# A change to a kernel

A Trainium2 kernel in Tile for eight cores. Each change is traced through the code before it is run; then its result is given, and at the end why.

## The inputs

From the reference program:

~~~python
D_MODEL = 1024
BATCH = 1
SEQ = 256
DEPTH = 2
ATT_HEADS = 8
ATT_HEAD_DIM = 64
ATT_WIDTH = ATT_HEADS * ATT_HEAD_DIM
MOBA_BLOCK = 256
MOBA_TOPK = 3
MOBA_Q_CHUNK = 32
RET_HEADS = 4
RET_HEAD_DIM = 128
RET_WIDTH = RET_HEADS * RET_HEAD_DIM
RET_CHUNK = 128
ROPE_BASE = 10000.0
IN_PROJ_WIDTH = 3 * ATT_WIDTH + 4 * RET_WIDTH
D_FF = 2816
N_EXPERTS = 8
TOP_K = 2
EXPERT_D_FF = 2816
MOE_GROUP = 128
EPS = 1e-6
kernel_name = "hymba_moba_retnet_moe_adaln"
_drawn_inputs = setup_float32
def setup_float32(seed: int = 0) -> dict:
    key = jax.random.key(0)
    ks = jax.random.split(key, 20)
    n_dense = (DEPTH + 1) // 2
    n_moe = DEPTH // 2
    D = D_MODEL
    def nrm(k, shape, scale):
        return jax.random.normal(k, shape, jnp.float32) * scale
    return {
        "x": nrm(ks[0], (BATCH, SEQ, D), 1.0),
        "c": nrm(ks[1], (BATCH, D), 1.0),
        "norm_mix_g": 1.0 + nrm(ks[2], (DEPTH, D), 0.05),
        "norm_ffn_g": 1.0 + nrm(ks[3], (DEPTH, D), 0.05),
        "ada_w": nrm(ks[4], (DEPTH, D, 6 * D), 0.5 * D ** -0.5),
        "ada_b": nrm(ks[5], (DEPTH, 6 * D), 0.02),
        "w_in": nrm(ks[6], (DEPTH, D, IN_PROJ_WIDTH), D ** -0.5),
        "w_out": nrm(ks[7], (DEPTH, ATT_WIDTH + RET_WIDTH, D), (ATT_WIDTH + RET_WIDTH) ** -0.5),
        "att_out_g": 1.0 + nrm(ks[8], (DEPTH, ATT_WIDTH), 0.05),
        "ret_out_g": 1.0 + nrm(ks[9], (DEPTH, RET_WIDTH), 0.05),
        "ffn_w_gate": nrm(ks[10], (n_dense, D, D_FF), D ** -0.5),
        "ffn_w_up": nrm(ks[11], (n_dense, D, D_FF), D ** -0.5),
        "ffn_w_down": nrm(ks[12], (n_dense, D_FF, D), D_FF ** -0.5),
        "router_w": nrm(ks[13], (n_moe, D, N_EXPERTS), D ** -0.5),
        "moe_w_gate": nrm(ks[14], (n_moe, N_EXPERTS, D, EXPERT_D_FF), D ** -0.5),
        "moe_w_up": nrm(ks[15], (n_moe, N_EXPERTS, D, EXPERT_D_FF), D ** -0.5),
        "moe_w_down": nrm(ks[16], (n_moe, N_EXPERTS, EXPERT_D_FF, D), EXPERT_D_FF ** -0.5),
        "final_norm_g": 1.0 + nrm(ks[17], (D,), 0.05),
    }
def setup_float32(seed=0):
    import zlib
    import numpy as np
    out = dict(_drawn_inputs(seed))
    spreads = {}
    factors = {'ret_out_g': 3.415, 'att_out_g': 3.289, 'norm_ffn_g': 3.251}
    for name, (base, spread) in spreads.items():
        noise = np.random.default_rng([zlib.crc32(name.encode()), seed]).standard_normal(out[name].shape)
        drawn = base * np.exp(spread * noise) if base else spread * noise
        out[name] = __import__('jax').numpy.asarray(drawn.astype(out[name].dtype))
    for name, factor in factors.items():
        out[name] = (out[name] * factor).astype(out[name].dtype)
    return out
def setup_inputs():
    return {k: jnp.asarray(v).astype(jnp.bfloat16) for k, v in setup_float32(0).items()}
~~~

## The kernel

This version passes the check below. Parts that the changes do not touch are left out, as marked.

~~~python
import contextlib
import ml_dtypes
import numpy as np
import concourse.bass as bass
import concourse.tile as tile
from concourse import mybir
BF = mybir.dt.bfloat16
F32 = mybir.dt.float32
U32 = mybir.dt.uint32
ALU = mybir.AluOpType
ACT = mybir.ActivationFunctionType
AX = mybir.AxisListType
# ... lines 13 to 20 stand in the diff
        "c": (None, ALL),
        "ada_w": (None, ALL, None),
        "att_out_g": (None, ALL),
        "ret_out_g": (None, ALL),
        "ffn_w_gate": (None, None, ALL),
        "ffn_w_up": (None, None, ALL),
        "ffn_w_down": (None, ALL, None),
# ... lines 28 to 31 left out
def _consts():
    bf = ml_dtypes.bfloat16
    p = np.arange(128)
    ident = np.eye(128)
    rot = np.zeros((128, 128))
    for d in range(64):
        rot[d + 64, d] = -1.0
        rot[d, d + 64] = 1.0
    ustrict = (p[:, None] < p[None, :]).astype(np.float64)
    uincl = (p[:, None] <= p[None, :]).astype(np.float64)
    ones = np.ones((128, 128))
    mean1024 = ones / 1024.0
    blk = np.zeros((128, 128))
    blk[:64, :64] = 1.0 / 512.0
    blk[64:, 64:] = 1.0 / 128.0
    cmask = np.where(p[None, :] <= p[:, None], 0.0, -1e30)
    freq = 10000.0 ** (-np.arange(64, dtype=np.float64) / 64)
# ... lines 49 to 57 stand in the diff
    for r in range(8):
        for t in range(2):
            diff = (128 * t + p[None, :]) - p[:, None]
# ... lines 61 to 67 stand in the diff
    nc = tc.nc
    out = outs[0]
    first_np, mats_np, dec_np, fcon_np = _consts()
    first_d = nc.inline_tensor(first_np, name="c_first")
    mats_d = nc.inline_tensor(mats_np, name="c_mats")
    dec_d = nc.inline_tensor(dec_np, name="c_dec")
    fcon_d = nc.inline_tensor(fcon_np, name="c_fcon")
    V, S, T, P = nc.vector, nc.scalar, nc.tensor, nc.gpsimd
    ld = nc.sync.dma_start
    ENG = mybir.EngineType
    pid = nc.sync.partition_id()
    half = pid >> 1
    with contextlib.ExitStack() as es:
        cp = es.enter_context(tc.tile_pool(name="cp", bufs=1))
        wp = es.enter_context(tc.tile_pool(name="wp", bufs=1))
        pp = es.enter_context(tc.psum_pool(name="pp", bufs=8))
        es1 = es.enter_context(contextlib.ExitStack())
        tp = es1.enter_context(tc.tile_pool(name="tp", bufs=1))
# ... lines 86 to 91 left out
        def ps(dt=F32, w=512):
            return pp.tile([128, w if dt == F32 else 1024], dt, tag="ps", name="ps")
        queue = []
        def release(inst, n):
            last = None
            for _ in range(n):
                if not queue:
                    return
                d = queue.pop(0)()
                if inst is not None:
                    dep(d, inst, mybir.DependencyClass.Sync)
                if last is not None:
                    after(d, last)
                last = d
        gu = cp.tile([128, 16, 8, 352], BF, name="gu")
        wd = cp.tile([128, 8, 3, 1024], BF, name="wd")
        FT = (0, 128, 224)
        for e in (7, 0, 1, 2, 3, 4, 5, 6):
            P.memset(wd[0:32, e, 2, :], 0.0)
        guf = gu[:].rearrange("p e k c -> p e (k c)")
        ada = [[guf[:, 15 - 3 * l - j, 0:2048] for j in range(3)] for l in range(2)]
        fg, fu = gu[:, 9], gu[:, 8]
        fd = wd[:, 7]
        rows = cp.tile([128, 128], BF, name="rows")
# ... lines 116 to 122 stand in the diff
        SEGS = [("qr", 128, 1536, 2), ("kr", 128, 2048, 2), ("qa", 64, 0, 1), ("ka", 64, 512, 1),
                ("ga", 64, 3072, 1), ("va", 64, 1024, 1), ("vr", 64, 2560, 1)]
        def add_w_in(l):
            w = wp.tile([128, 8, 576], BF, tag="w_in", name="w_in")
            wdr = ins["w_in"][l].rearrange("(k p) c -> p k c", p=128)
            o = 0
            for nm, n, base, kind in SEGS:
                off = (half * 128 if kind == 2 else pid * 64) + base
                queue.append(lambda o=o, n=n, off=off: ld(out=w[:, :, o:o + n], in_=wdr[:, :, bass.ds(off, n)]))
                o += n
            return w
        def add_w_out(l):
            w = wp.tile([128, 8, 1024], BF, tag="w_out", name="w_out")
            for h in range(2):
                for q in range(2):
                    queue.append(lambda h=h, q=q: ld(
                        out=w[64 * h:64 * h + 64, 4 * q:4 * q + 4],
                        in_=ins["w_out"][l, 512 * h + 256 * q:512 * h + 256 * q + 256, :].rearrange("(r p) c -> p r c", p=64)))
            return w
        def add_expert(dst_g, dst_u, dst_d, g, u, d):
            queue.append(lambda: ld(out=dst_g, in_=g.rearrange("(k p) c -> p k c", p=128)))
            queue.append(lambda: ld(out=dst_u, in_=u.rearrange("(k p) c -> p k c", p=128)))
            queue.append(lambda: ld(out=dst_d[:, 0:2, :], in_=d[0:256, :].rearrange("(k p) c -> p k c", p=128)))
            queue.append(lambda: ld(out=dst_d[32:128, 2, :], in_=d[256:352, :]))
        def add_ada(l, j):
            queue.append(lambda: ld(out=ada[l][j], in_=ins["ada_w"][l, :, 2048 * j:2048 * j + 2048]))
        crow = cp.tile([1, 128], BF, name="crow")
        ld(out=crow[:], in_=ins["c"][0:1, :])
        add_ada(0, 0)
        release(None, 1)
# ... lines 153 to 158 left out
        queue.append(lambda: ld(out=mats[:], in_=mats_d[:, :]))
        queue.append(lambda: ld(out=dec[:], in_=dec_d[bass.ds(pid, 1), :, :].rearrange("a p c -> (a p) c")))
        queue.append(lambda: ld(out=rows2[0:8, :], in_=ins["final_norm_g"].rearrange("(k p) -> k p", p=128)))
        for l in range(2):
            for a, nm in ((0, "att_out_g"), (64, "ret_out_g")):
                queue.append(lambda l=l, a=a, nm=nm: ld(out=rows2[8 + l:9 + l, a:a + 64], in_=ins[nm][l:l + 1, :]))
# ... lines 165 to 168 left out
        queue.append(lambda: ld(out=fcon[:], in_=fcon_d[:, :]))
        queue.append(lambda: ld(out=wr[:], in_=ins["router_w"][0].rearrange("(k p) e -> p k e", p=128)))
        for j in range(3):
            add_ada(1, j)
        ident = first[:, 0:128]
        mean1024 = first[:, 128:256]
        rot = mats[:, 0:128]
        cos = mats[:, 128:384]
        sin = mats[:, 384:640]
        cmask = mats[:, 640:768]
# ... lines 179 to 188 stand in the diff
        cvec = cp.tile([128, 1], F32, name="cvec")
        V.tensor_copy(cvec[:], pt[:, 0:1])
        th = tp.tile([128, 1], F32, name="th")
        thi = S.activation(th[:], cvec[:], ACT.Tanh, scale=0.5)
        cs = cp.tile([128, 1], BF, name="cs")
        cs2 = tp.tile([128, 1], F32, name="cs2")
        V.scalar_tensor_tensor(cs2[:], th[:], 1.0, cvec[:], op0=ALU.add, op1=ALU.mult)
        V.tensor_scalar(cs[:], cs2[:], 0.5, None, op0=ALU.mult)
        pt = ps(BF)
        T.transpose(pt[:, 0:128], rows[:, :], ident)
        vec = cp.tile([128, 128], F32, name="vec")
        V.tensor_copy(vec[:], pt[:, 0:128])
        vec2 = cp.tile([128, 10], F32, name="vec2")
        fing = vec2[:, 0:8]
        gh = cp.tile([128, 2], F32, name="gh")
        def gains_in():
            pt = ps(BF)
            T.transpose(pt[:, 0:10], rows2[0:10, :], ident[0:10, 0:10])
            V.tensor_copy(vec2[:], pt[:, 0:10])
            V.tensor_copy(gh[0:64], vec2[0:64, 8:10])
            V.tensor_scalar(gh[64:128], vec2[64:128, 8:10], 0.5, None, op0=ALU.mult)
        def mod_part(l, j0, j1):
            pm = ps()
# ... lines 212 to 215 left out
        mod = cp.tile([128, 2, 48], F32, name="mod")
        modf = mod[:].rearrange("p l j -> p (l j)")
        scl = cp.tile([128, 4, 8], F32, name="scl")
        def exchanges(*items):
            with tc.collective(replica_groups=G8, shared_outs=[i[0] for i in items], sems=len(items)) as cc:
                incs = [cc.remote_dma_broadcast_einops(d, s_, remote_sem=r, **kw)
                        for (d, s_, kw), r in zip(items, cc.sems)]
                for (d, s_, kw), r, inc in zip(items, cc.sems, incs):
                    cc.wait_inc(r, inc, acquire=[d])
        def exchange(dst, src, **kw):
            exchanges((dst, src, kw))
        GATHER = dict(repeat="R p f -> S p R f")
        A2A = dict(rearrange="R p S f -> S p R f")
        def make_scale(l, i):
            g = vec[:, (96 if i == 0 else 112) + 8 * l:(96 if i == 0 else 112) + 8 * l + 8]
            V.scalar_tensor_tensor(scl[:, 2 * l + i, :], mod[:, l, 24 * i + 8:24 * i + 16], 1.0, g,
                                   op0=ALU.add, op1=ALU.mult)
        class Mod:
# ... lines 234 to 239 left out
            def part(self):
                pm = mod_part(self.l, self.j0, self.j1)
                self.inst = V.tensor_copy(self.a[:], pm[:, 0:self.n])
            def item(self):
                return (self.r[:], self.a[:], GATHER)
            def finish(self):
                m = modf[:, self.o:self.o + self.n]
                V.tensor_reduce(m, self.r[:].rearrange("p r j -> p j r"), axis=AX.X, op=ALU.add)
                V.tensor_tensor(m, m, vec[:, self.o:self.o + self.n], op=ALU.add)
        m00, m01, m1 = Mod(0, 0, 16), Mod(0, 16, 48), Mod(1, 0, 48)
        m00.part()
        exchanges(m00.item())
        release(m00.inst, 2)
        m00.finish()
        make_scale(0, 0)
        xT = cp.tile([128, 8, 32], F32, name="xT")
        pt = ps(BF)
        for k in range(8):
            T.transpose(pt[:, 32 * k:32 * k + 32], xs[:, 128 * k:128 * k + 128], ident[0:32, 0:32])
        V.tensor_copy(xT[:].rearrange("p k t -> p (k t)"), pt[:, 0:256])
        def bc(ap):
            return ap.unsqueeze(2).to_broadcast([128, 8, 32])
        def bk(ap):
            return ap.unsqueeze(1).to_broadcast([ap.shape[0], 8, 32])
        epst = cp.tile([128, 1], F32, name="epst")
        V.memset(epst[:], EPS)
        one = cp.tile([128, 1], F32, name="one")
        V.memset(one[:], 1.0)
        table = [None]
        def ln_table(*prev):
            i = S.add_instruction(mybir.InstLoadActFuncSet(
                name=nc.get_next_instruction_name(), engine=ENG.Activation, ins=[], outs=[], act_func_set_id=6))
# ... lines 272 to 274 left out
        def rsqrt(o, i, eps):
            after(S.activation(o, i, ACT.Ln, bias=eps), table[0])
            return S.activation(o, o, ACT.Exp, scale=-0.5)
        def use_tanh(prev):
            d = tp.tile([128, 1], F32, tag="dummy", name="dummy")
            after(S.activation(d[:], one[:], ACT.Tanh), prev)
        ln_table(thi)
        def rstd_of_x():
            sq = tp.tile([128, 8, 32], BF, tag="sq", name="sq")
            V.tensor_tensor(sq[:], xT[:], xT[:], op=ALU.mult)
            pr = ps()
            for k in range(8):
                T.matmul(pr[:, 0:32], lhsT=mean1024, rhs=sq[:, k, :], start=k == 0, stop=k == 7)
            rs = tp.tile([128, 32], F32, tag="rs", name="rs", bufs=2)
            return rs, rsqrt(rs[:], pr[:, 0:32], epst[:])
        def norm_own(l, i, f32=False):
            xa = tp.tile([128, 8, 32], F32, tag="xa", name="xa")
            P.tensor_tensor(xa[:], xT[:], bc(scl[:, 2 * l + i, :]), op=ALU.mult)
            rs, e = rstd_of_x()
            use_tanh(e)
            V.tensor_tensor(xa[:], xa[:], bk(rs[:]), op=ALU.mult)
            ho = tp.tile([128, 8, 32], BF, tag="ho", name="ho")
            if f32:
                V.tensor_tensor(xa[:], xa[:], bc(mod[:, l, 24 * i:24 * i + 8]), op=ALU.add)
                return xa, V.tensor_copy(ho[:], xa[:]), ho
            return xa, V.tensor_tensor(ho[:], xa[:], bc(mod[:, l, 24 * i:24 * i + 8]), op=ALU.add), ho
        def norm_gather(l, i, n):
            _, inst, ho = norm_own(l, i)
            hT = tp.tile([128, 8, 8, 32], BF, tag="hT", name="hT")
            exchanges(*[(hT[:, 4 * h:4 * h + 4], ho[:, 4 * h:4 * h + 4, :], dict(repeat="R p k t -> S p k R t"))
                        for h in range(2)])
            release(inst, n)
            return hT
        def mixer(l, w_in, w_out, n1, n2, extra=None):
            hT = norm_gather(l, 0, n1)
            pq, pqk, pgv = [ps(), ps()], ps(), ps()
            for h in range(2):
                for o, n, dst in ((0, 128, pq[0]), (128, 128, pq[1]), (256, 128, pqk)):
                    for k in range(4 * h, 4 * h + 4):
                        T.matmul(dst[:, 0:256], lhsT=w_in[:, k, o:o + n], rhs=hT[:, k, :, :], start=k == 0, stop=k == 7)
            qs = tp.tile([128, 2, 256], BF, tag="qs", name="qs")
            for t in range(2):
                S.copy(qs[:, t, :], pq[t][:, 0:256])
            prot = ps()
            for t in range(2):
                T.matmul(prot[:, 256 * t:256 * t + 256], lhsT=rot, rhs=qs[:, t, :], start=True, stop=True)
            qa = tp.tile([64, 256], BF, tag="qa", name="qa")
            ka = tp.tile([64, 256], BF, tag="ka", name="ka")
            S.activation(qa[:], pqk[0:64, 0:256], ACT.Copy, scale=0.125)
            V.tensor_copy(ka[:], pqk[64:128, 0:256])
            pss = [ps(), ps()]
            T.matmul(pss[0][:, 0:128], lhsT=ident, rhs=cmask, start=True, stop=False)
            T.matmul(pss[0][:, 0:128], lhsT=qa[:, 0:128], rhs=ka[:, 0:128], start=False, stop=True)
            T.matmul(pss[1][:, 128:256], lhsT=ident, rhs=cmask, start=True, stop=False)
            T.matmul(pss[1][:, 0:128], lhsT=qa[:, 128:256], rhs=ka[:, 0:128], start=False, stop=False)
            T.matmul(pss[1][:, 128:256], lhsT=qa[:, 128:256], rhs=ka[:, 128:256], start=False, stop=True)
            for k in range(8):
                T.matmul(pgv[64:128, 0:256], lhsT=w_in[:, k, 384:448], rhs=hT[:, k, :, :],
                         start=k == 0, stop=k == 7)
            for j in range(2):
                for k in range(8):
                    T.matmul(pgv[:, 256 + 128 * j:384 + 128 * j], lhsT=hT[:, k, 4 * j:4 * j + 4, :],
                             rhs=w_in[:, k, 448:576], start=k == 0, stop=k == 7)
# ... lines 338 to 340 left out
            t1 = tp.tile([128, 2, 256], BF, tag="t1", name="t1")
            V.tensor_tensor(t1[:], qs[:], cos.unsqueeze(1).to_broadcast([128, 2, 256]), op=ALU.mult)
            t2 = tp.tile([128, 2, 256], BF, tag="t2", name="t2")
            V.tensor_tensor(t2[:], prot[:].rearrange("p (a t) -> p a t", a=2),
                            sin.unsqueeze(1).to_broadcast([128, 2, 256]), op=ALU.mult)
            qr = tp.tile([128, 2, 256], BF, tag="qr", name="qr")
            V.tensor_tensor(qr[:], t1[:], t2[:], op=ALU.add)
# ... lines 348 to 351 left out
            for qt, (a, b) in enumerate(((0, 128), (128, 384))):
                V.tensor_reduce(nm[:, qt:qt + 1], pss[qt][:, 0:b - a], axis=AX.X, op=ALU.max, negate=True)
                ei = S.activation(pe[:, a:b], pss[qt][:, 0:b - a], ACT.Exp, bias=nm[:, qt:qt + 1], accum_out=sm[:, qt:qt + 1])
            ptp = ps(BF)
            for qt, (a, b) in enumerate(((0, 128), (128, 384))):
                V.reciprocal(ri[:, qt:qt + 1], sm[:, qt:qt + 1])
                V.tensor_scalar(pe[:, a:b], pe[:, a:b], ri[:, qt:qt + 1], None, op0=ALU.mult)
                for c in range(a, b, 128):
                    T.transpose(ptp[:, c:c + 128], pe[:, c:c + 128], ident)
            prs = ps()
# ... lines 362 to 364 left out
            V.tensor_tensor(sT[:], prs[:, 0:384], dec[:], op=ALU.mult)
            va = tp.tile([128, 256], BF, tag="va", name="va")
            S.copy(va[:], pgv[:, 256:512])
            pay = tp.tile([128, 8, 2, 32], BF, tag="pay", name="pay")
            tg = tp.tile([128, 256], F32, tag="tg", name="tg")
            ti = S.activation(tg[64:128, :], pgv[64:128, 0:256], ACT.Tanh, scale=0.5)
            V.scalar_tensor_tensor(tg[64:128, :], tg[64:128, :], 1.0, pgv[64:128, 0:256], op0=ALU.add, op1=ALU.mult)
            P.tensor_scalar(pay[64:128, :, 1, :], tg[64:128, :].rearrange("p (s t) -> p s t", t=32),
                            gains[64:128, :], None, op0=ALU.mult)
            P.tensor_copy(pay[0:64, :, 1, :], gains[0:64, :].unsqueeze(2).to_broadcast([64, 8, 32]))
            pT = tp.tile([128, 384], BF, tag="pT", name="pT")
            S.copy(pT[:], ptp[:, 0:384])
            ln_table(ei, ti)
            po = ps()
            for src, c0, p0 in ((sT, 64, 64), (pT, 0, 0)):
                T.matmul(po[p0:p0 + 64, 0:256], lhsT=va[:, c0:c0 + 64], rhs=src[:, 0:256], start=True, stop=False)
                T.matmul(po[p0:p0 + 64, 128:256], lhsT=va[:, 128 + c0:128 + c0 + 64], rhs=src[:, 256:384],
# ... lines 382 to 384 left out
            S.copy(pay[64:128, :, 0, :], po[64:128, 0:256].rearrange("p (s t) -> p s t", t=32))
            i2 = V.tensor_copy(pay[0:64, :, 0, :], po[0:64, 0:256].rearrange("p (s t) -> p s t", t=32))
            ot = tp.tile([128, 8, 2, 32], BF, tag="ot", name="ot")
            item = (ot[:].rearrange("p r a t -> p r (a t)"), pay[:].rearrange("p s a t -> p s (a t)"), A2A)
            if extra:
                exchanges(extra.item(), item)
                release(i2, n2)
                extra.finish()
            else:
                exchanges(item)
                release(i2, n2)
            sq = tp.tile([128, 8, 32], BF, tag="sq", name="sq")
            V.tensor_tensor(sq[:], ot[:, :, 0, :], ot[:, :, 0, :], op=ALU.mult)
            og = tp.tile([128, 8, 32], F32, tag="og", name="og")
            P.tensor_tensor(og[:], ot[:, :, 0, :], ot[:, :, 1, :], op=ALU.mult)
            pa = ps()
            for r in range(8):
                T.matmul(pa[0:64, 0:32], lhsT=blk[:, 0:64], rhs=sq[:, r, :], start=r == 0, stop=r == 7)
            pr = ps()
            for a in range(2):
                T.matmul(pr[64:128, 0:128], lhsT=blk[:, 64:128],
# ... lines 406 to 409 left out
            on = tp.tile([128, 8, 32], BF, tag="on", name="on")
            V.tensor_tensor(on[0:64], og[0:64], rs[0:64, 0, :].unsqueeze(1).to_broadcast([64, 8, 32]), op=ALU.mult)
            V.tensor_tensor(on[64:128].rearrange("p (h a) t -> p h a t", a=2),
                            og[64:128].rearrange("p (h a) t -> p h a t", a=2),
                            rs[64:128].unsqueeze(2).to_broadcast([64, 4, 2, 32]), op=ALU.mult)
            po = ps()
            for m in range(8):
                for r in range(8):
                    T.matmul(po[:, 32 * m:32 * m + 32], lhsT=w_out[:, r, 128 * m:128 * m + 128], rhs=on[:, r, :],
                             start=r == 0, stop=r == 7)
            add_residual(po, mod[:, l, 16:24])
        def add_residual(po, g):
            tmp = tp.tile([128, 8, 32], F32, tag="res", name="res")
            V.tensor_tensor(tmp[:], po[:, 0:256].rearrange("p (k t) -> p k t", t=32), bc(g), op=ALU.mult)
            V.tensor_tensor(xT[:], xT[:], tmp[:], op=ALU.add)
# ... lines 425 to 431 stand in the diff
            for pj, w in ((pgt, fg), (put, fu)):
                for k in range(8):
                    T.matmul(pj[:, 0:256], lhsT=w[:, k, FT[f]:FT[f] + 128], rhs=hT[:, k, :, :],
                             start=k == 0, stop=k == 7)
            t1 = tp.tile([128, 256], F32, tag="tg", name="sg")
            i1 = S.activation(t1[:], pgt[:, 0:256], ACT.Tanh, scale=0.5)
            V.scalar_tensor_tensor(t1[:], t1[:], 1.0, pgt[:, 0:256], op0=ALU.add, op1=ALU.mult)
            V.scalar_tensor_tensor(act[:, f, :], t1[:], 0.5, put[:, 0:256], op0=ALU.mult, op1=ALU.mult)
        ln_table(i1)
        pay = tp.tile([128, 2, 8, 4, 32], BF, name="rpay")
        rec = tp.tile([128, 2, 8, 128], BF, tag="hT", name="rrec")
        for m in range(8):
            pd = ps()
            for f in range(3):
                T.matmul(pd[:, 0:256], lhsT=fd[:, f, 128 * m:128 * m + 128], rhs=act[:, f, :],
                         start=f == 0, stop=f == 2)
            cpy = S.copy if m % 2 else V.tensor_copy
            i2 = cpy(pay[:, m // 4, :, m % 4, :], pd[:, 0:256].rearrange("p (s t) -> p s t", t=32))
        m1.part()
        exchanges(*[(rec[:, h], pay[:, h].rearrange("p s m t -> p s (m t)"), A2A) for h in range(2)], m1.item())
        w_out1 = add_w_out(1)
# ... lines 453 to 459 stand in the diff
                T.matmul(po[:, 128 * h:128 * h + 128], lhsT=ident, rhs=rec[:, h, r, :], start=r == 0, stop=r == 7)
        m1.finish()
        make_scale(1, 0)
        make_scale(1, 1)
        add_residual(po, mod[:, 0, 40:48])
        mixer(1, w_in1, w_out1, 7, 4)
        es1.close()
        tp = es.enter_context(tc.tile_pool(name="tm", bufs=1))
        wr32 = tp.tile([128, 8, 8], F32, name="wr32")
        P.tensor_copy(wr32[:], wr[:])
        xa, inst, ho = norm_own(1, 1, True)
        plg = ps()
# ... lines 472 to 482 stand in the diff
        htok = tp.tile([128, 2, 128], BF, name="htok")
        S.copy(htok[:].rearrange("p j f -> p (j f)"), pt[:, 0:256])
        plt = ps()
        for j in range(2):
            T.transpose(plt[:, 8 * j:8 * j + 8], lga[:, 4 * j:4 * j + 4, :], identf[0:8, 0:8])
        lg = tp.tile([128, 2, 8], F32, name="lg")
        V.tensor_copy(lg[:].rearrange("p j e -> p (j e)"), plt[:, 0:16])
# ... lines 490 to 496 left out
        def b8(ap):
            return ap.unsqueeze(2).to_broadcast([128, 2, 8])
        i8 = iota8.unsqueeze(1).to_broadcast([128, 2, 8])
        sel = [tp.tile([128, 2, 8], F32, name=f"sel{i}") for i in range(2)]
        for i in range(2):
            V.tensor_tensor(sel[i][:], i8, b8(mif[:, :, i]), op=ALU.is_equal)
        mskb = tp.tile([128, 2, 8], BF, name="mskb")
        V.tensor_tensor(mskb[:], sel[0][:], sel[1][:], op=ALU.add)
        ppos = ps()
        T.matmul(ppos[:, 0:8], lhsT=ustr, rhs=mskb[:, 0, :], start=True, stop=True)
        T.matmul(ppos[:, 8:16], lhsT=ustr, rhs=mskb[:, 1, :], start=True, stop=False)
        T.matmul(ppos[:, 8:16], lhsT=ones, rhs=mskb[:, 0, :], start=False, stop=True)
        for j in range(2):
            T.matmul(ppos[0:8, 16:17], lhsT=mskb[:, j, :], rhs=ones[:, 0:1], start=j == 0, stop=j == 1)
# ... lines 511 to 605 stand in the diff
            ee = tp.tile([128, 2], F32, name="ee")
            S.activation(ee[:], dd[:], ACT.Exp)
            V.tensor_scalar(dd[:], ee[:], 1.0, None, op0=ALU.add)
            V.reciprocal(wts[:, :, 0], dd[:])
            V.tensor_tensor(wts[:, :, 1], ee[:], wts[:, :, 0], op=ALU.mult)
            wsel = tp.tile([128, 2, 8], F32, name="wsel")
            wse2 = tp.tile([128, 2, 8], F32, name="wse2")
            V.tensor_tensor(wsel[:], sel[0][:], b8(wts[:, :, 0]), op=ALU.mult)
# ... lines 614 to 677 stand in the diff
        fr = tp.tile([128, 8, 32], BF, name="fr")
        exchanges((fr[:], fo[:].rearrange("p (s t) -> p s t", t=32), A2A))
        tmp = tp.tile([128, 8, 32], F32, tag="res", name="res")
        V.tensor_tensor(tmp[:], fr[:], bc(mod[:, 1, 40:48]), op=ALU.mult)
        V.tensor_tensor(xT[:], xT[:], tmp[:], op=ALU.add)
        xa = tp.tile([128, 8, 32], F32, tag="xa", name="xa")
        P.tensor_tensor(xa[:], xT[:], bc(fing), op=ALU.mult)
        rs, _ = rstd_of_x()
        ho = tp.tile([128, 8, 32], BF, tag="ho", name="ho")
        V.tensor_tensor(ho[:], xa[:], bk(rs[:]), op=ALU.mult)
        pt = ps(BF)
        for k in range(8):
            q = 32 * (k // 2)
            T.transpose(pt[q:q + 32, 128 * (k % 2):128 * (k % 2) + 128], ho[:, k, :], ident)
        om = tp.tile([128, 256], BF, name="om")
        V.tensor_copy(om[:], pt[:, 0:256])
        oa = tp.tile([128, 8, 256], BF, tag="big", name="oa")
        exchange(oa[:], om[:], **GATHER)
# ... lines 696 to 698 left out
~~~

## The check

Each version is built for the chip and then run in the instruction-level simulator with its race detector on. The run must end, and the outputs must be finite and agree with the reference within bounds. A version can fail by a data race, a semaphore race, a deadlock, NaN or inf, wrong values, a read of memory that it has not written, or a refusal by the build. The simulator fills memory that was never written with NaN and refuses most reads of bytes that still belong to an earlier tile. Tile gives a tile its slot at its first write; tiles of one tag take their slots in the order in which the code first writes them, while other ready work may be reordered; a deadlock over slots is found when the kernel is built.

## Change 1, to the kernel above

~~~diff
--- before.py
+++ after.py
@@ -13,8 +13,8 @@
 ALL = ("core_a", "core_b", "hbm")
 G8 = [list(range(8))]
 EPS = 1e-6
-OV = 448
-NF = OV + 8
+OV = 256
+NF = OV + 12
 def input_shard_spec():
     return {
         "x": (None, ALL, None),
@@ -49,9 +49,9 @@
     ang = np.arange(256)[None, :] * freq[:, None]
     cos = np.concatenate([np.cos(ang)] * 2, 0)
     sin = np.concatenate([np.sin(ang)] * 2, 0)
-    iota64 = np.broadcast_to(np.arange(1.0, 65.0), (128, 64))
+    iota128 = np.broadcast_to(np.arange(1.0, 129.0), (128, 128))
     first = np.concatenate([ident, mean1024], 1).astype(bf)
-    mats = np.concatenate([rot, cos, sin, cmask, blk, ustrict, ones, iota64,
+    mats = np.concatenate([rot, cos, sin, cmask, blk, ustrict, ones, iota128,
                            ustrict[:, 0:8], uincl[:, 0:8]], 1).astype(bf)
     lg = np.log(1.0 - 2.0 ** (-5.0 - np.arange(4)))
     dec = np.zeros((8, 128, 256))
@@ -61,7 +61,7 @@
             dec[r, :, 128 * t:128 * t + 128] = np.where(
                 diff >= 0, np.exp(np.maximum(diff, 0) * lg[r // 2]), 0.0) * 128 ** -0.5
     dec = np.concatenate([dec, dec[:, :, 0:128]], 2).astype(bf)
-    row = np.concatenate([np.arange(OV), np.arange(8)]).astype(np.float32)
+    row = np.concatenate([np.arange(OV), np.arange(8), np.arange(4)]).astype(np.float32)
     fcon = np.concatenate([np.broadcast_to(row, (128, row.size)), np.eye(128)], 1).astype(np.float32)
     return first, mats, dec, np.ascontiguousarray(fcon)
 def kernel(tc, ins, outs):
@@ -116,7 +116,7 @@
         rows2 = cp.tile([16, 128], BF, name="rows2")
         xs = tp.tile([32, 1024], BF, name="xs")
         first = cp.tile([128, 256], BF, name="first")
-        mats = cp.tile([128, 1232], BF, name="mats")
+        mats = cp.tile([128, 1296], BF, name="mats")
         dec = cp.tile([128, 384], BF, name="dec")
         fcon = cp.tile([128, NF + 128], F32, name="fcon")
         wr = cp.tile([128, 8, 8], BF, name="wr")
@@ -179,10 +179,11 @@
         blk = mats[:, 768:896]
         ustr = mats[:, 896:1024]
         ones = mats[:, 1024:1152]
-        iota64 = mats[:, 1152:1216]
-        cum8 = mats[0:8, 1216:1232]
+        iota128 = mats[:, 1152:1280]
+        cum8 = mats[0:8, 1280:1296]
         iotaov = fcon[:, 0:OV]
         iota8 = fcon[:, OV:OV + 8]
+        iota4 = fcon[:, OV + 8:OV + 12]
         identf = fcon[:, NF:NF + 128]
         pt = ps(BF)
         T.transpose(pt[:, 0:1], crow[:], ident[0:1, 0:1])
@@ -425,7 +426,7 @@
         mixer(0, w_in0, w_out0, 18, 6, m01)
         make_scale(0, 1)
         w_in1 = add_w_in(1)
-        hT = norm_gather(0, 1, 9)
+        hT = norm_gather(0, 1, 7)
         act = tp.tile([128, 3, 256], BF, name="fact")
         for f in range(3):
             pgt, put = ps(), ps()
@@ -453,7 +454,7 @@
         for e in range(8):
             add_expert(gu[:, 2 * e], gu[:, 2 * e + 1], wd[:, e],
                        ins["moe_w_gate"][0, e], ins["moe_w_up"][0, e], ins["moe_w_down"][0, e])
-        release(i2, 3)
+        release(i2, 5)
         po = ps()
         for h in range(2):
             for r in range(8):
@@ -472,11 +473,11 @@
         for k in range(8):
             T.matmul(plg[0:8, 0:32], lhsT=wr32[:, k, :], rhs=xa[:, k, :], start=k == 0, stop=k == 7)
         lgo = tp.tile([8, 32], F32, name="lgo")
-        V.tensor_copy(lgo[:], plg[0:8, 0:32])
+        inst = V.tensor_copy(lgo[:], plg[0:8, 0:32])
         lga = tp.tile([8, 8, 32], F32, name="lga")
         hf = tp.tile([128, 8, 32], BF, name="hf")
-        exchanges((lga[:], lgo[:], GATHER), (hf[:], ho[:], A2A))
-        release(inst, 3)
+        exchanges((hf[:], ho[:], A2A), (lga[:], lgo[:], GATHER))
+        release(inst, 4)
         pt = ps(BF)
         for j in range(2):
             T.transpose(pt[:, 128 * j:128 * j + 128], hf[:, 4 * j:4 * j + 4, :], ident)
@@ -511,95 +512,65 @@
         posm = tp.tile([128, 2, 8], BF, name="posm")
         V.scalar_tensor_tensor(posm[:].rearrange("p j e -> p (j e)"), ppos[:, 0:16], 1.0,
                                mskb[:].rearrange("p j e -> p (j e)"), op0=ALU.add, op1=ALU.mult)
-        G = tp.tile([128, 2, 8, 64], BF, name="G")
-        hso = tp.tile([128, 512], BF, name="hso")
-        pgat = ps()
-        for a, b in ((0, 2), (2, 4), (4, 8)):
+        G = tp.tile([128, 2, 8, 128], BF, tag="G", name="G")
+        hso = tp.tile([128, 1024], BF, name="hso")
+        pieces = ((0, 1), (1, 2), (2, 4), (4, 8))
+        for a, b in pieces:
             n = b - a
             for j in range(2):
-                V.tensor_tensor(G[:, j, a:b], iota64.unsqueeze(1).to_broadcast([128, n, 64]),
-                                posm[:, j, a:b].unsqueeze(2).to_broadcast([128, n, 64]), op=ALU.is_equal)
+                V.tensor_tensor(G[:, j, a:b], iota128.unsqueeze(1).to_broadcast([128, n, 128]),
+                                posm[:, j, a:b].unsqueeze(2).to_broadcast([128, n, 128]), op=ALU.is_equal)
+            pgat = ps()
             for j in range(2):
-                T.matmul(pgat[:, 64 * a:64 * b], lhsT=htok[:, j, :], rhs=G[:, j, a:b], start=j == 0, stop=j == 1)
-            i1 = S.copy(hso[:, 64 * a:64 * b], pgat[:, 64 * a:64 * b])
+                T.matmul(pgat[:, 0:128 * n], lhsT=htok[:, j, :], rhs=G[:, j, a:b], start=j == 0, stop=j == 1)
+            i1 = S.copy(hso[:, 128 * a:128 * b], pgat[:, 0:128 * n])
         hs = wp.tile([128, 8, 1024], BF, tag="w_out", name="hs")
-        exchanges(*[(hs[:, :, OV + a:OV + b], hso[:, a:b], GATHER) for a, b in ((0, 128), (128, 256), (256, 512))])
+        exchanges(*[(hs[:, :, 128 * a:128 * b], hso[:, 128 * a:128 * b], GATHER) for a, b in pieces])
         release(i1, 4)
-        cnt = tp.tile([8, 1], F32, name="cnt")
-        V.tensor_copy(cnt[:], ppos[0:8, 16:17])
-        nov = tp.tile([8, 2], F32, name="nov")
-        V.tensor_scalar(nov[:, 0:1], cnt[:], 64.0, None, op0=ALU.is_gt)
-        V.scalar_tensor_tensor(nov[:, 1:2], cnt[:], 128.0, nov[:, 0:1], op0=ALU.is_gt, op1=ALU.add)
-        V.scalar_tensor_tensor(nov[:, 0:1], cnt[:], 192.0, nov[:, 1:2], op0=ALU.is_gt, op1=ALU.add)
-        novr = tp.tile([8, 128], BF, name="novr")
-        V.tensor_copy(novr[:], nov[:, 0:1].to_broadcast([8, 128]))
-        pcum = ps()
-        T.matmul(pcum[:, 0:16], lhsT=novr[:], rhs=cum8, start=True, stop=True)
-        ovb = tp.tile([128, 16], F32, name="ovb")
-        V.tensor_copy(ovb[:], pcum[:, 0:16])
-        tbl = tp.tile([1, 16], mybir.dt.int32, name="tbl")
-        V.tensor_tensor(tbl[:, 0:8], ovb[0:1, 8:16], ovb[0:1, 0:8], op=ALU.subtract)
-        V.tensor_scalar(tbl[:, 8:16], ovb[0:1, 0:8], 64.0, None, op0=ALU.mult)
-        ovs = tp.tile([128, 2, 8], F32, name="ovs")
-        V.scalar_tensor_tensor(ovs[:], ovb[:, 0:8].unsqueeze(1).to_broadcast([128, 2, 8]), 64.0, posm[:],
-                               op0=ALU.mult, op1=ALU.add)
-        big = tp.tile([128, 2, 8], F32, name="big")
-        V.scalar_tensor_tensor(ovs[:], posm[:], 64.5, ovs[:], op0=ALU.is_gt, op1=ALU.mult)
-        slot = tp.tile([128, 2, 2], F32, name="slot")
-        for i in range(2):
-            V.tensor_tensor(big[:], ovs[:], sel[i][:], op=ALU.mult)
-            V.tensor_reduce(slot[:, :, i], big[:], axis=AX.X, op=ALU.add)
-        V.tensor_scalar(slot[:], slot[:], -65.0, None, op0=ALU.add)
-        GO = tp.tile([128, 2, OV], BF, name="GO")
-        GW = tp.tile([128, 2, OV], BF, name="GW")
-        for j in range(2):
-            V.tensor_scalar(GO[:, j, :], iotaov, slot[:, j, 0:1], None, op0=ALU.is_equal)
-            V.scalar_tensor_tensor(GO[:, j, :], iotaov, slot[:, j, 1:2], GO[:, j, :], op0=ALU.is_equal, op1=ALU.add)
-        pgo = ps()
-        for j in range(2):
-            T.matmul(pgo[:, 0:OV], lhsT=htok[:, j, :], rhs=GO[:, j, :], start=j == 0, stop=j == 1)
+        acc = ps()
+        gwT = tp.tile([128, 8, 256], BF, tag="big", name="gwT")
+        gwO = tp.tile([128, 2, 256], BF, name="gwO")
         hoo = tp.tile([128, OV], BF, name="hoo")
-        S.copy(hoo[:], pgo[:, 0:OV])
-        exchanges((hs[:, :, 0:OV], hoo[:], GATHER))
-        acc = ps()
-        started = [False]
-        def expert_block(e, rhs, dst):
-            pgu = ps()
-            t1 = tp.tile([128, 192], F32, tag="et", name="et", bufs=2)
-            ac = tp.tile([128, 3, 64], BF, tag="ea", name="ea", bufs=2)
+        tbl = tp.tile([1, 8], mybir.dt.int32, name="tbl")
+        opt = wp.tile([128, 8, 576], BF, tag="w_in", name="opt")
+        hov, opay = opt[:, :, 0:256], opt[:, :, 256:512]
+        def expert_block(e):
+            ac = tp.tile([128, 3, 128], BF, tag="ea", name="ea", bufs=2)
             for f in range(3):
-                a, b = 64 * f, 64 * f + 64
+                pgu = ps()
                 for w in range(2):
                     for k in range(8):
-                        T.matmul(pgu[:, 192 * w + a:192 * w + b], lhsT=gu[:, 2 * e + w, k, FT[f]:FT[f] + 128],
-                                 rhs=rhs(k), start=k == 0, stop=k == 7)
-                S.activation(t1[:, a:b], pgu[:, a:b], ACT.Tanh, scale=0.5)
-                V.scalar_tensor_tensor(t1[:, a:b], t1[:, a:b], 1.0, pgu[:, a:b], op0=ALU.add, op1=ALU.mult)
-                V.scalar_tensor_tensor(ac[:, f, :], t1[:, a:b], 0.5, pgu[:, 192 + a:192 + b],
-                                       op0=ALU.mult, op1=ALU.mult)
-            pd = ps()
+                        T.matmul(pgu[:, 128 * w:128 * w + 128], lhsT=gu[:, 2 * e + w, k, FT[f]:FT[f] + 128],
+                                 rhs=hs[:, k, 128 * e:128 * e + 128], start=k == 0, stop=k == 7)
+                t1 = tp.tile([128, 128], F32, tag="et", name="et", bufs=2)
+                S.activation(t1[:], pgu[:, 0:128], ACT.Tanh, scale=0.5)
+                V.scalar_tensor_tensor(t1[:], t1[:], 1.0, pgu[:, 0:128], op0=ALU.add, op1=ALU.mult)
+                V.scalar_tensor_tensor(ac[:, f, :], t1[:], 0.5, pgu[:, 128:256], op0=ALU.mult, op1=ALU.mult)
+            pd = [ps(), ps()]
             for f in range(3):
                 for m in range(8):
-                    i1 = T.matmul(pd[:, 64 * m:64 * m + 64], lhsT=wd[:, e, f, 128 * m:128 * m + 128],
-                                  rhs=ac[:, f, :], start=f == 0 and m == 0, stop=f == 2 and m == 7)
+                    mm = m % 4
+                    i1 = T.matmul(pd[m // 4][:, 128 * mm:128 * mm + 128], lhsT=wd[:, e, f, 128 * m:128 * m + 128],
+                                  rhs=ac[:, f, :], start=f == 0 and mm == 0, stop=f == 2 and mm == 3)
                     if f == 0:
-                        if m == 0:
+                        if mm == 0:
                             opener = i1
                         else:
                             after(i1, opener)
-            pv3 = pd[:].rearrange("p (m c) -> p m c", c=64)
-            S.copy(dst(0, 4), pv3[:, 0:4])
-            return V.tensor_copy(dst(4, 8), pv3[:, 4:8])
-        def combine(rec, n, st, last):
+            pay = tp.tile([128, 8, 128], BF, tag="mpay", name="mpay", bufs=2)
+            S.copy(pay[:, 0:4].rearrange("p m c -> p (m c)"), pd[0][:])
+            i1 = V.tensor_copy(pay[:, 4:8].rearrange("p m c -> p (m c)"), pd[1][:])
+            rec = tp.tile([128, 8, 128], BF, tag="mrec", name="mrec", bufs=2)
+            exchanges((rec[:], pay[:], A2A))
+            return rec, i1
+        def combine(rec, st):
             py = ps()
             for r in range(8):
-                T.matmul(py[0:n, 0:128], lhsT=rec[:, r, :], rhs=ident, start=r == 0, stop=r == 7)
+                T.matmul(py[:, 0:128], lhsT=rec[:, r, :], rhs=ident, start=r == 0, stop=r == 7)
             ys = tp.tile([128, 128], BF, tag="ys", name="ys", bufs=2)
-            V.tensor_copy(ys[0:n], py[0:n, 0:128])
-            T.matmul(acc[:, 0:256], lhsT=ys[0:n], rhs=gwT[0:n, st, :], start=not started[0], stop=last)
-            started[0] = True
-        gwT = tp.tile([128, 8, 256], BF, tag="big", name="gwT")
-        def scatter_matrices():
+            V.tensor_copy(ys[:], py[:, 0:128])
+            return T.matmul(acc[:, 0:256], lhsT=ys[:], rhs=gwT[:, st, :], start=st == 0, stop=st == 7)
+        def routing_rest():
             wts = tp.tile([128, 2, 2], F32, name="wts")
             dd = tp.tile([128, 2], F32, name="dd")
             V.tensor_tensor(dd[:], mx[:, :, 1], mx[:, :, 0], op=ALU.subtract)
@@ -614,64 +585,117 @@
             V.tensor_tensor(wse2[:], sel[1][:], b8(wts[:, :, 1]), op=ALU.mult)
             wselb = tp.tile([128, 2, 8], BF, name="wselb")
             V.tensor_tensor(wselb[:], wsel[:], wse2[:], op=ALU.add)
-            gw = tp.tile([128, 2, 8, 64], BF, name="gw")
+            for h in range(2):
+                for j in range(2):
+                    V.tensor_tensor(G[:, j, 4 * h:4 * h + 4], G[:, j, 4 * h:4 * h + 4],
+                                    wselb[:, j, 4 * h:4 * h + 4].unsqueeze(2).to_broadcast([128, 4, 128]), op=ALU.mult)
+                pt = ps(BF)
+                for st in range(4):
+                    for j in range(2):
+                        T.transpose(pt[:, 256 * st + 128 * j:256 * st + 128 * j + 128], G[:, j, 4 * h + st, :], ident)
+                S.copy(gwT[:, 4 * h:4 * h + 4, :].rearrange("p s t -> p (s t)"), pt[:])
+            cnt = tp.tile([8, 1], F32, name="cnt")
+            V.tensor_copy(cnt[:], ppos[0:8, 16:17])
+            nov = tp.tile([8, 2], F32, name="nov")
+            V.tensor_scalar(nov[:, 0:1], cnt[:], 128.0, None, op0=ALU.is_gt)
+            V.scalar_tensor_tensor(nov[:, 1:2], cnt[:], 192.0, nov[:, 0:1], op0=ALU.is_gt, op1=ALU.add)
+            novr = tp.tile([8, 128], BF, name="novr")
+            V.tensor_copy(novr[:], nov[:, 1:2].to_broadcast([8, 128]))
+            pcum = ps()
+            T.matmul(pcum[:, 0:16], lhsT=novr[:], rhs=cum8, start=True, stop=True)
+            ovb = tp.tile([128, 16], F32, name="ovb")
+            V.tensor_copy(ovb[:], pcum[:, 0:16])
+            le = tp.tile([1, 4, 8], F32, name="le")
+            V.tensor_tensor(le[:], iota4[0:1].unsqueeze(2).to_broadcast([1, 4, 8]),
+                            ovb[0:1, 8:16].unsqueeze(1).to_broadcast([1, 4, 8]), op=ALU.is_ge)
+            tf = tp.tile([1, 8], F32, name="tf")
+            V.memset(tf[:], 0.0)
+            V.tensor_reduce(tf[:, 0:4], le[:], axis=AX.X, op=ALU.add)
+            V.tensor_scalar(tf[:, 0:4], tf[:, 0:4], 7.0, None, op0=ALU.min)
+            V.tensor_copy(tf[:, 4:5], ovb[0:1, 15:16])
+            V.tensor_copy(tbl[:], tf[:])
+            ovs = tp.tile([128, 2, 8], F32, name="ovs")
+            V.scalar_tensor_tensor(ovs[:], ovb[:, 0:8].unsqueeze(1).to_broadcast([128, 2, 8]), 64.0, posm[:],
+                                   op0=ALU.mult, op1=ALU.add)
+            V.scalar_tensor_tensor(ovs[:], posm[:], 128.5, ovs[:], op0=ALU.is_gt, op1=ALU.mult)
+            slot = tp.tile([128, 2, 2], F32, name="slot")
+            for i in range(2):
+                V.tensor_tensor(wsel[:], ovs[:], sel[i][:], op=ALU.mult)
+                V.tensor_reduce(slot[:, :, i], wsel[:], axis=AX.X, op=ALU.add)
+            V.tensor_scalar(slot[:], slot[:], -129.0, None, op0=ALU.add)
+            GO = tp.tile([128, 2, OV], BF, name="GO")
+            GW = tp.tile([128, 2, OV], BF, name="GW")
             for j in range(2):
-                V.tensor_tensor(gw[:, j], G[:, j], wselb[:, j, :].unsqueeze(2).to_broadcast([128, 8, 64]), op=ALU.mult)
+                V.tensor_scalar(GO[:, j, :], iotaov, slot[:, j, 0:1], None, op0=ALU.is_equal)
+                V.scalar_tensor_tensor(GO[:, j, :], iotaov, slot[:, j, 1:2], GO[:, j, :], op0=ALU.is_equal, op1=ALU.add)
+            pgo = ps()
+            for j in range(2):
+                T.matmul(pgo[:, 0:OV], lhsT=htok[:, j, :], rhs=GO[:, j, :], start=j == 0, stop=j == 1)
+            S.copy(hoo[:], pgo[:, 0:OV])
             for j in range(2):
                 V.tensor_scalar(GW[:, j, :], iotaov, slot[:, j, 1:2], wts[:, j, 1:2], op0=ALU.is_equal, op1=ALU.mult)
                 V.tensor_scalar(GO[:, j, :], iotaov, slot[:, j, 0:1], wts[:, j, 0:1], op0=ALU.is_equal, op1=ALU.mult)
                 V.tensor_tensor(GW[:, j, :], GW[:, j, :], GO[:, j, :], op=ALU.add)
-            def make_gwT(src, n, first_tile):
-                pt = ps(BF)
-                for st in range((n + 127) // 128):
-                    w = min(128, n - 128 * st)
-                    for j in range(2):
-                        T.transpose(pt[0:w, 256 * st + 128 * j:256 * st + 128 * j + 128],
-                                    src[:, j, 128 * st:128 * st + w], ident)
-                full = n // 128
-                S.copy(gwT[:, first_tile:first_tile + full, :].rearrange("p s t -> p (s t)"), pt[:, 0:256 * full])
-                if n % 128:
-                    S.copy(gwT[0:n % 128, first_tile + full, :], pt[0:n % 128, 256 * full:256 * full + 256])
-            make_gwT(gw[:].rearrange("p j e c -> p j (e c)"), 512, 0)
-            make_gwT(GW[:], OV, 4)
-        opt = wp.tile([128, 8, 576], BF, tag="w_in", name="opt")
-        P.memset(opt[:, :, 0:OV], 0.0)
-        engs = [ENG.PE, ENG.Activation, ENG.DVE]
+            pt = ps(BF)
+            for st in range(2):
+                for j in range(2):
+                    T.transpose(pt[:, 256 * st + 128 * j:256 * st + 128 * j + 128], GW[:, j, 128 * st:128 * st + 128], ident)
+            S.copy(gwO[:].rearrange("p s t -> p (s t)"), pt[:, 0:512])
+            P.memset(opay[:], 0.0)
         recs = []
-        for q in range(4):
-            pay = tp.tile([128, 8, 128], BF, tag="mpay", name="mpay", bufs=2)
+        for e in range(8):
+            rec, i1 = expert_block(e)
+            recs.append(rec)
+            if e == 0:
+                release(i1, 99)
+                routing_rest()
+            if e:
+                combine(recs[e - 1], e - 1)
+        engs = [ENG.PE, ENG.Activation, ENG.DVE, ENG.Pool]
+        nb = nc.values_load(tbl[0:1, 4:5], engines=engs, min_val=0, max_val=4)
+        eb = [nc.values_load(tbl[0:1, b:b + 1], engines=[ENG.PE], min_val=0, max_val=7) for b in range(4)]
+        def overflow(b):
+            pgu, pt, pys = banks[0:2], banks[2], banks[3:5]
+            for w in range(2):
+                for k in range(8):
+                    T.matmul(pgu[w][0:64, 0:352], lhsT=hov[:, k, 64 * b:64 * b + 64],
+                             rhs=gu[:, bass.ds(eb[b] * 2 + w, 1), k, :].rearrange("p a c -> p (a c)"),
+                             start=k == 0, stop=k == 7)
+            t1 = tp.tile([64, 352], F32, tag="ot1", name="ot1")
+            ac = tp.tile([64, 352], BF, tag="oac", name="oac")
+            S.activation(t1[:], pgu[0][0:64, 0:352], ACT.Tanh, scale=0.5)
+            V.scalar_tensor_tensor(t1[:], t1[:], 1.0, pgu[0][0:64, 0:352], op0=ALU.add, op1=ALU.mult)
+            V.scalar_tensor_tensor(ac[:], t1[:], 0.5, pgu[1][0:64, 0:352], op0=ALU.mult, op1=ALU.mult)
+            for f in range(3):
+                T.transpose(pt[:, 64 * f:64 * f + 64], ac[:, FT[f]:FT[f] + 128], ident[0:64, 0:64])
+            at = tp.tile([128, 3, 64], BF, tag="oat", name="oat")
+            V.tensor_copy(at[:].rearrange("p f c -> p (f c)"), pt[:, 0:192])
             for h in range(2):
-                e = 2 * q + h
-                i1 = expert_block(e, lambda k: hs[:, k, OV + 64 * e:OV + 64 * e + 64],
-                                  lambda a, b: pay[:, a:b, 64 * h:64 * h + 64])
-                if e == 0:
-                    release(i1, 99)
-                    scatter_matrices()
-                    _, nv = nc.values_load_multi_w_load_instructions(tbl[0:1, 0:8], engines=engs, min_val=0, max_val=3)
-                    _, off = nc.values_load_multi_w_load_instructions(
-                        tbl[0:1, 8:16], engines=engs[1:], min_val=0, max_val=OV - 64,
-                        skip_runtime_bounds_check_because="512 routed slots leave at most seven blocks; unused ones are not read")
-                def more(lvl):
-                    with tc.If(nv[e] > lvl):
-                        hx = tp.tile([128, 8, 64], BF, tag="hx", name="hx", bufs=2)
-                        o = off[e] + 64 * lvl
-                        V.tensor_copy(hx[:, 0:4], hs[:, 0:4, bass.ds(o, 64)])
-                        S.copy(hx[:, 4:8], hs[:, 4:8, bass.ds(o, 64)])
-                        expert_block(e, lambda k: hx[:, k, :], lambda a, b: opt[:, a:b, bass.ds(o, 64)])
-                        if lvl < 2:
-                            more(lvl + 1)
-                more(0)
-            rec = tp.tile([128, 8, 128], BF, tag="mrec", name="mrec", bufs=2)
-            exchanges((rec[:], pay[:], A2A))
-            recs.append(rec)
-            if q:
-                combine(recs[q - 1], 128, q - 1, False)
-        orec = wp.tile([128, 8, 1024], BF, tag="w_out", name="orec")[:, :, 0:OV]
-        exchanges((orec, opt[:, :, 0:OV], A2A))
-        combine(recs[3], 128, 3, False)
-        for i in range(4):
-            n = min(128, OV - 128 * i)
-            combine(orec[:, :, 128 * i:128 * i + n], n, 4 + i, i == 3)
+                py = pys[h]
+                for f in range(3):
+                    T.matmul(py[0:64, :], lhsT=at[:, f, :],
+                             rhs=wd[:, bass.ds(eb[b], 1), f, 512 * h:512 * h + 512].rearrange("p a c -> p (a c)"),
+                             start=f == 0, stop=f == 2)
+                p0, c0 = 64 * (b % 2), 128 * (b // 2)
+                (V.tensor_copy if h else S.copy)(opay[p0:p0 + 64, 4 * h:4 * h + 4, c0:c0 + 128],
+                                                 py[0:64, :].rearrange("p (s c) -> p s c", c=128))
+            if b < 3:
+                with tc.If(nb > b + 1):
+                    overflow(b + 1)
+        with tc.If(nb > 0):
+            banks = [ps(), ps(), ps(BF), ps(), ps()]
+            exchanges((hov, hoo[:], GATHER))
+            overflow(0)
+            orec = tp.tile([128, 8, 2, 128], BF, tag="G", name="orec")
+            exchanges((orec[:].rearrange("p r a c -> p r (a c)"), opay, A2A))
+            for st in range(2):
+                py = banks[st]
+                for r in range(8):
+                    T.matmul(py[:, 0:128], lhsT=ident, rhs=orec[:, r, st, :], start=r == 0, stop=r == 7)
+                ys = tp.tile([128, 128], BF, tag="ys", name="ys", bufs=2)
+                V.tensor_copy(ys[:], py[:, 0:128])
+                T.matmul(acc[:, 0:256], lhsT=ys[:], rhs=gwO[:, st, :], start=False, stop=False)
+        combine(recs[7], 7)
         fo = tp.tile([128, 256], BF, name="fo")
         i1 = S.copy(fo[:], acc[:, 0:256])
         ln_table(i1)
~~~

### Trace

1. Hunks in order.
 - Constants: `OV` 448→256, `NF = OV + 12`, `iota64`→`iota128`, `row` gains `arange(4)`, `mats` 1232→1296 wide; view `cum8` moves and `iota4` is new.
 - `release` counts: 9→7 and 3→5. The router exchange swaps its two items, takes `inst` from the `lgo` copy, and releases 4 instead of 3.
 - `G` grows to 128 slots per expert, with pieces (0,1),(1,2),(2,4),(4,8), a fresh `pgat` bank each, and `hs` filled by four gathers.
 - `expert_block(e)` works on 128 slots with three `pgu` banks and two `pd` banks, and one exchange per expert.
 - `routing_rest` builds `gwT`, the overflow tables, `hoo`, `gwO`, and zeroes `opay`.
 - The overflow becomes one `tc.If(nb > 0)` holding two collectives, nested Ifs, five banks, and `orec` under tag `G`.

2. Constant offsets. Does `mats` match its views? 128+256+256+128+128+128+128 = 1152, then 128 gives 1280, then 16 gives 1296, so `iota128 = mats[:, 1152:1280]` and `mats[0:8, 1280:1296]` fit. `row` has 256+8+4 = 268 = `NF`, and `identf` starts there. Values up to 128 in `iota128` and up to 256 in `posm` are exact in bf16.

3. Release counts. Could a weight now be read before its load is in the code? Let X be the items queued before `w_in1`. The passing code used `w_in1` in the second mixer, whose `norm_gather` releases 7 before the first matmul, after 9+3. That bounds only X+7 ≤ 19, so it does not by itself prove that seven suffice for the FFN and `ada(1,*)`. Lines 153-158 and 165-168 are left out. The visible tail of the early queue is `fcon`, `wr` and three `add_ada(1, j)`.

4. Correction to the weak point in step 3: the visible kinds can be tallied. Before `w_in1` the kernel needs two more layer-0 `ada` loads, 7 `w_in0`, `mats`, `dec`, `final_norm_g`, 4 gains, 4 `w_out0`, 4 FFN items, then the 5 tail items: 29. Releases before `norm_gather` are 2+18+6 = 26, so about 3 remain, the `ada(1,*)` loads, and 7 covers them plus four of `w_in1`. The 5 later finish `w_in1` and take two of `w_out1`. The sum 7+5 equals 9+3, so everything afterwards is at least as early. The tally rests partly on unseen lines.

5. Expert 0 before `release(i1, 99)`. Its last item is number X+7+4+4 = X+15. Releases by then are 12+11+4+4 = 31, so with X near 3 expert 0 is present. Experts 1 to 7 are read after the 99.

6. Gather. `pgat[:, 0:128 * n]` has n = 1, 1, 2, 4, at most 512 fp32, one bank. `hso[:, 128a:128b]` feeds `hs[:, :, 128a:128b]`; the last piece ends at column 1024. Every column read by `hs[:, k, 128 * e:128 * e + 128]` is written by one of the four items.

7. `expert_block`, PSUM. `pgu` holds gate in 0:128 and up in 128:256. The `start` of w=1 clears the bank's written-bits, as the Trainium skill's PSUM page describes, but gate has finished its eight steps in issue order, and its data stays. `pd`: m=0 and m=4 open banks 0 and 1 with `start`, and `after(i1, opener)` holds the other f=0 matmuls behind their opener. Columns 128·mm, mm 0..3, fill 512. The ScalarE and VectorE copies read different banks, so no collision arises there.

8. Slots. `mrec` has two buffers: at e=2 the third `rec` needs `combine(recs[0], 0)`, emitted at e=1. At e=7, slots hold experts 6 and 7, and `combine(recs[6], 6)` follows. `recs[7]` stays for the end and the If takes no `mrec`. `mpay` is freed by its own exchange. PSUM: `ppos` lives until `cnt`, `acc` is first written in `combine(.., 0)`; five banks in the If plus `acc` make six of eight. No cycle shows.

9. `routing_rest` values. `G` is scaled in place after the gather matmuls read it; the dependency is on the same tile. `pt` takes 4×256 bf16 = 2 KiB. `gwT[:, 4h+st]` becomes slots by tokens for expert 4h+st, which `combine(rec, st)` uses. `gwT` is complete in code before e=1's combine.

10. Overflow tables. `nov` is (cnt>128)+(cnt>192), at most 2 since cnt ≤ 256. With 512 routes, 256+256 gives 4 blocks, 193+129+129 gives 4, and a fifth would exceed 512. So `max_val=4` and `OV=256` hold. Example: expert 3 with 140: the inclusive prefix is 0,0,0,1,1…, so block 0 counts three entries ≤ 0 and gives e=3. Position 129 gives slot 64·0+129−129 = 0; positions below 128.5 give −129, matching nothing. The `min` with 7 bounds unused entries.

11. Overflow shapes. `pgu[w][0:64, 0:352]` contracts `hov` [128,64] with `gu` [128,352]. `FT` = 0,128,224 overlaps rows 224:256, but `wd[0:32, e, 2, :]` is zero and the load fills only 32:128. Block b lands in partitions 64(b%2), columns 128(b//2), agreeing with `gwO[:, st]`. `orec[:, r, st, :]` is already slots by D, so `lhsT=ident` sums over cores without transposing. Unfilled `opay` is zeroed by `P.memset`, so no NaN reaches `acc`.

12. Operand legality. In the new code Pool computes only on `opay`, in SBUF; every PSUM read is VectorE or ScalarE. `eb` is used only by PE, where it is loaded; `nb` is loaded on PE, ACT, DVE and Pool. Is a collective inside a conditional symmetric? `lga` is gathered on all cores, so every core computes the same `nb`. Which engines issue the ready signals and waits is not printed, and the Trainium skill does not say whether this builder accepts a collective there; adding `ENG.Pool` covers the engine likeliest to issue it.

13. `acc` group: `start=st == 0`, the If adds with `start=False, stop=False`, `combine(recs[7], 7)` closes. The bank belongs to `acc` alone, so no other `start` clears its bits. If nb is 0, `hov`, `orec` and `gwO` are simply unread.

14. Space. `G` +2048, `hso` +1024, `gwO` +1024, `ea` +768 and the overflow scratch of about 2.5 KiB stand against `gw` −2048, `hx` −2048, `GO`/`GW` −1536, `et` −512, `fcon` −752 and `hoo` −384. Growth is a few hundred bytes; the total cannot be formed from the printed lines.

15. Weighing. No certain fault was found. The riskiest new access is the pair of exchanges in `tc.If(nb > 0)`, with `orec` reusing `G`'s slot; symmetry closes through `lga`, and the slot closes through the transposes of `G` in `routing_rest`, which precede it. The remaining doubt is a build refusal or hang from a collective inside a conditional. The forecast is a pass.

Verdict before the run: it passes the check (chance of passing: 73 in 100).

### Result

The version passed the check.

## Why change 1 passed

A near version deadlocked:

~~~text
concourse.bass_interp.DeadlockException: Deadlock detected!
Tile ps_2195 (needed by I-2194, BassTileConditionalBlock from kernel.py::684) is waiting for a slot of tag 'ps' (without tag= or offset=, a tile's tag is its name) of pool 'pp' (bufs=8); only 1 of that tag's slots is held (by ps_1119), but this control-flow block can't start until as many are free as its body uses.
If the tiles on a line above must be live at the same time, raise bufs= for their tag or give some of them another tag.
Core 0, ins I-2317, InstRemoteDMABroadcastHostgenTriggerAnt from kernel.py::222 deadlocked waiting for instruction I-2268, InstTensorCopy from kernel.py::681 to complete in instruction I-2317
[cut]
~~~

From that version to this one:

~~~diff
--- before.py
+++ after.py
@@ -656,5 +656,5 @@
         eb = [nc.values_load(tbl[0:1, b:b + 1], engines=[ENG.PE], min_val=0, max_val=7) for b in range(4)]
         def overflow(b):
-            pgu = [ps(), ps()]
+            pgu, pt, pys = banks[0:2], banks[2], banks[3:5]
             for w in range(2):
                 for k in range(8):
@@ -667,5 +667,4 @@
             V.scalar_tensor_tensor(t1[:], t1[:], 1.0, pgu[0][0:64, 0:352], op0=ALU.add, op1=ALU.mult)
             V.scalar_tensor_tensor(ac[:], t1[:], 0.5, pgu[1][0:64, 0:352], op0=ALU.mult, op1=ALU.mult)
-            pt = ps(BF)
             for f in range(3):
                 T.transpose(pt[:, 64 * f:64 * f + 64], ac[:, FT[f]:FT[f] + 128], ident[0:64, 0:64])
@@ -673,5 +672,5 @@
             V.tensor_copy(at[:].rearrange("p f c -> p (f c)"), pt[:, 0:192])
             for h in range(2):
-                py = ps()
+                py = pys[h]
                 for f in range(3):
                     T.matmul(py[0:64, :], lhsT=at[:, f, :],
@@ -685,4 +684,5 @@
                     overflow(b + 1)
         with tc.If(nb > 0):
+            banks = [ps(), ps(), ps(BF), ps(), ps()]
             exchanges((hov, hoo[:], GATHER))
             overflow(0)
@@ -690,5 +690,5 @@
             exchanges((orec[:].rearrange("p r a c -> p r (a c)"), opay, A2A))
             for st in range(2):
-                py = ps()
+                py = banks[st]
                 for r in range(8):
                     T.matmul(py[:, 0:128], lhsT=ident, rhs=orec[:, r, st, :], start=r == 0, stop=r == 7)
~~~

What broke the near version was the PSUM bank budget of the conditional. The rule comes from the near version's message: a control-flow block "can't start until as many are free as its body uses", and tag `ps` has eight slots.

The near version made its tiles inside `overflow(b)`: two for `pgu`, one `pt` and two `py`, five per level. Counted over all nested levels, the arm of `nb > 1` holds 15, that of `nb > 2` 10 and that of `nb > 3` 5. The message shows one slot held, by `ps_1119` (likely `acc`), so seven were free. Fifteen or ten cannot fit. By the hunk headers, line 684 of that version is `with tc.If(nb > b + 1):`, so the blocked I-2194 is one of those nested blocks. The five tiles of one level alone would have fitted in seven, which suggests that the count takes in the arms nested inside; the message does not say so, and the part shown does not name the outer arm, which comes to 22 by the same count. The other stuck item, a broadcast waiting for the I-2268 copy, fits the `opay` exchange waiting behind them.

This version writes `banks = [ps(), ps(), ps(BF), ps(), ps()]` once in the outer arm, and `pgu, pt, pys = banks[0:2], banks[2], banks[3:5]` in each level. The nested arms then make no `ps` tile, and `py = banks[st]` adds none after them. The outer body needs five; with `acc` that is six of eight. Each level reuses the banks serially.

On a chip. No chip run of this version is shown, and a pass in the simulator leaves that open.

The trace in hindsight. The forecast was right. Step 8 decided it: "five banks in the If plus `acc` make six of eight". It did not state that, as the message puts it, a block "can't start until as many are free as its body uses", or that nested arms seem to count towards it. It therefore did not see that taking `banks` once, outside `overflow`, is what matters, and step 15 named the two exchanges as the riskiest access instead. Steps 3 to 5 rested partly on left-out lines, and step 12 on a guess about which engine issues the collective. The result settles for the simulator that the build accepts exchanges inside this conditional, and that the release counts and the space suffice.

To carry over. When a Tile conditional is nested or recursive and a tile that its body does not use holds one of a tag's slots, count every tile of that tag that its whole body makes, nested arms included, and compare that with the free slots of the tag. Tiles shared by the levels should be made once in the outermost arm.
